# A change to a kernel

A Trainium2 kernel in raw Bass. Each change is traced through the code before it is run; then its result is given, and at the end why.

## The inputs

From the reference program:

~~~python
D_MODEL = 1024
BATCH = 1
SEQ = 512
DEPTH = 1
MEM_LEN = 256
D_MIX = D_MODEL
SSD_DIM = D_MIX // 2
SSD_HEAD_DIM = 64
SSD_HEADS = SSD_DIM // SSD_HEAD_DIM
SSD_GROUPS = 2
SSD_STATE = 64
CONV_K = 4
CHUNK = 128
SB_DIM = D_MIX - SSD_DIM
SB_HEAD_DIM = 64
SB_HEADS = SB_DIM // SB_HEAD_DIM
Q_BLOCK = 128
XA_HEADS = 4
XA_HEAD_DIM = 128
XA_DIM = XA_HEADS * XA_HEAD_DIM
D_FF = 4 * D_MODEL
EPS = 1e-5
GN = SSD_GROUPS * SSD_STATE
CONV_DIM = SSD_DIM + 2 * GN
IN_DIM = SSD_DIM + CONV_DIM + SSD_HEADS + 3 * SB_DIM
DEPTH_2 = 2
CHUNK_2 = 64
N_META = 16
N_MIXERS = 2
EPS_2 = 1e-6
GLA_HEADS = 4
GLA_KEY = D_MODEL // 2
GLA_DK = GLA_KEY // GLA_HEADS
GLA_DV = D_MODEL // GLA_HEADS
GLA_GATE_RANK = 16
GLA_TAU = 16.0
GLA_IN = 2 * GLA_KEY + 2 * D_MODEL
ATT_HEADS = 8
ATT_HEAD_DIM = D_MODEL // ATT_HEADS
KV_LATENT = 256
IDX_HEADS = 8
IDX_DIM = 64
TOPK_MAX = 256
DSA_IN = ATT_HEADS * ATT_HEAD_DIM + KV_LATENT + IDX_HEADS * IDX_DIM + IDX_DIM + IDX_HEADS
REL_BUCKETS = 32
def setup_inputs(seed=0):
    out = dict(first_inputs(seed))
    for name, value in second_inputs(seed + 1).items():
        if name != "x":
            out[name + "_2"] = value
    return out
def setup_inputs(seed=0):
    import zlib
    import numpy as np
    out = dict(_drawn_inputs(seed))
    spreads = {}
    factors = {'norm_xa_g': 8.0, 'norm_mem_g': 6.289, 'dsa_g_kv_2': 4.302}
    for name, (base, spread) in spreads.items():
        noise = np.random.default_rng([zlib.crc32(name.encode()), seed]).standard_normal(out[name].shape)
        drawn = base * np.exp(spread * noise) if base else spread * noise
        out[name] = __import__('jax').numpy.asarray(drawn.astype(out[name].dtype))
    for name, factor in factors.items():
        out[name] = (out[name] * factor).astype(out[name].dtype)
    return out
~~~

## The kernel

This version passes the check below. Parts that the changes do not touch are left out, as marked.

~~~python
from contextlib import ExitStack
import numpy as np
import concourse.bass as bass
from concourse import mybir
F32 = mybir.dt.float32
F32R = mybir.dt.float32r
ALU = mybir.AluOpType
ACT = mybir.ActivationFunctionType
AX = mybir.AxisListType
P = 128
D = 1024
KD = D // P
# ... lines 13 to 25 left out
UNIT = 2048
# ... lines 27 to 30 left out
def swiglu_layers(n, tokens):
    rows = []
    for part, tiles in zip("abc", (8, 8, 6)):
        rows += [(f"up{n}{part}", tiles, 8, 2, tokens, False), (f"dn{n}{part}", 4, tiles, 2, tokens, False)]
    return rows
LAYERS = [
# ... lines 37 to 44 left out
    *swiglu_layers(0, T2),
    ("kw", 1, 8, 1, T2, False), ("qi", 2, 8, 2, S1, False), ("c", 1, 8, 2, T2, False),
    ("aq", 4, 8, 2, S1, False), ("dk", 1, 2, 8, T2, False), ("dv", 1, 2, 5, T2, True),
    ("a_out", 4, 8, 2, S1, False),
# ... lines 49 to 55 stand in the diff
        self.name, self.units, self.kc, self.tpu, self.n, self.token_major = row
        self.unit0, self.tile0 = unit0, tile0
        self.tiles_end = tile0 + self.units * self.tpu
        self.last = row is LAYERS[-1]
        self.quads = QUADS.get(self.name, ())
        self.unrolled = self.name.startswith(("ff1", "up"))
    def tile(self, j, m, i):
        n = self.tile0 + j * self.tpu + m
        return n % 2, n // 2 + i * self.tpu, n + 2 * i * self.tpu
# ... lines 65 to 76 left out
def places(rows):
    out, at = {}, 0
    for name, n in rows:
        out[name] = (at, n)
        at += n
    return out, at
def bucket_runs():
# ... lines 84 to 91 left out
    return [(s, e, int(b[s])) for s, e in zip(cuts[:-1], cuts[1:])], len(rel)
def build(nc, weights, x_t, mem_t, meta_t, cols, consts, w_a2b, rel_t, rel_dram, w_sums, out):
# ... lines 94 to 96 left out
    with ctx:
        def sb(name, shape, dt=F32, scope=ctx):
            return scope.enter_context(nc.sbuf_tensor(name, shape, dt))
# ... lines 100 to 102 left out
        def sem(name):
            if name not in sems:
                sems[name] = ctx.enter_context(nc.semaphore(name))
            return sems[name]
        h = sb("h", [P, KD, T2])
        w_raw = sb("w_raw", [P, 2, UNIT])
# ... lines 109 to 198 left out
        k_all = sb("k_all", [P, KD, T2], scope=after_v)
        p_t = sb("p_t", [P, 2, 4, S1], scope=after_v)
        after_v.close()
# ... lines 202 to 209 stand in the diff
        vt_raw_scope.close()
        vt_lo = sb("vt_lo", [P, 4, 4, HALF], F32R, scope=quad_scope)
        quad_scope.close()
# ... lines 213 to 238 left out
        seen_bias = sb("seen_bias", [P, 2, sum(META + P * n for n in range(1, 5))], scope=phase)
# ... lines 240 to 248 left out
        def link(eng, ins):
            name = f"{eng.engine.name}_chain"
            chains[name] = chains.get(name, 0) + 1
            ins.then_inc(sem(name), 1)
            eng.wait_ge(sem(name), chains[name])
# ... lines 254 to 259 left out
        def one(t, k, a, b):
            return t[:, bass.ds(k, 1), a:b].rearrange("p a n -> p (a n)")
# ... lines 262 to 267 left out
        quad_units = [L.unit0 + u for L in layer.values() for u in L.quads]
        quad_seq = {u: q for q, u in enumerate(quad_units)}
# ... lines 270 to 277 left out
        def w_block(t, unit, a, b):
            return t[:, unit % 2, a * BLOCK_W:b * BLOCK_W]
        def quad_rows(run, t, a, b):
            units = [layer[run[0]].unit0 + u for u in run[1]]
            if t is w_sums:
                t = t[quad_seq[units[0]]:quad_seq[units[-1]] + 1]
            else:
                t = t[units[0]:units[-1] + 1:units[1] - units[0] if len(units) > 1 else 1]
            return t[:, :, a * BLOCK_W:b * BLOCK_W].rearrange("q p n -> p q n")
        def sums_made(group):
            return 16 * sum(len(SUM_RUNS[g]) for g in list(SUM_RUNS)[0:list(SUM_RUNS).index(group) + 1])
        def pool_quad_base(pool, group, *parts):
            for run in SUM_RUNS[group]:
                if run[0][3] in parts:
                    pool.dma_start(quad_rows(run, w_sums, 0, 4), quad_rows(run, weights, 0, 4))\
                        .then_inc(sem("sum_base"), 16)
        def pool_quad_pairs(pool, group):
            pool.wait_ge(sem("sum_base"), sums_made(group))
            for run in SUM_RUNS[group]:
                pool.dma_start(quad_rows(run, w_sums, 3, 4), quad_rows(run, weights, 0, 1), accum_op=ALU.add)\
                    .then_inc(sem("sum_s1"), 16)
                pool.dma_start(quad_rows(run, w_sums, 0, 1), quad_rows(run, weights, 1, 2), accum_op=ALU.add)\
                    .then_inc(sem("sum_s3"), 16)
        def pool_quad_triples(pool, group):
            pool.wait_ge(sem("sum_s1"), sums_made(group))
            for run in SUM_RUNS[group]:
                pool.dma_start(quad_rows(run, w_sums, 1, 2), quad_rows(run, w_sums, 3, 4), accum_op=ALU.add)\
                    .then_inc(sem("sum_s2"), 16)
        def pool_quad_fours(pool, group):
# ... lines 307 to 310 left out
            for run in SUM_RUNS[group]:
                pool.dma_start(quad_rows(run, w_sums, 2, 3), quad_rows(run, w_sums, 1, 2), accum_op=ALU.add)\
                    .then_inc(sem("sum_s4"), 16)
        def sp_unit(sp, unit):
            s, q = unit % 2, quad_seq.get(unit)
            if unit > 1:
                sp.wait_ge(sem("w_lo_ready"), unit - 1)
            if q is None:
                sp.dma_start(w_raw[:, s, :], weights[unit]).then_inc(sem(f"w_loaded{s}"), 16)
                return
# ... lines 321 to 327 stand in the diff
            sp.wait_ge(sem("sum_s4"), made)
            sp.dma_start(w_sum[:, :], w_sums[q][:, 0:3 * BLOCK_W]).then_inc(sem("quad_sums"), 16)
        def quad_hi(act, unit, part, tiles_before):
            q = quad_seq[unit]
            if part == 0:
                act.wait_ge(sem("lin_done"), tiles_before)
                act.wait_ge(sem(f"w_loaded{unit % 2}"), 16 * (unit // 2 + 1))
                nc.scalar.activation(w_block(w_hi, unit, 1, 2), w_block(w_raw, unit, 1, 2), ACT.Copy)\
                    .then_inc(sem("quad_w_hi"), 1)
            elif part == 1:
# ... lines 338 to 354 stand in the diff
            dve.wait_ge(sem("quad_w_hi"), 3 * q + part + 1)
            nc.vector.tensor_tensor(w_block(w_lo, unit, a, b), w_block(w_raw, unit, a, b),
                                    w_block(w_hi, unit, a, b).bitcast(F32), ALU.subtract)\
                .then_inc(sem("quad_w_lo"), 1)
        def for_units(eng, L, body, peel=False):
# ... lines 360 to 369 left out
        def split_width(unit, i):
            if isinstance(i, int):
                L = [L for L in layer.values() if L.unit0 <= unit + 2 * i][-1]
# ... lines 373 to 375 left out
        def split_hi(act, unit, i, tiles_before):
# ... lines 377 to 381 left out
            nc.scalar.activation(w_hi[:, s, 0:n], w_raw[:, s, 0:n], ACT.Copy).then_inc(sem("w_hi_ready"), 1)
        def split_lo(dve, unit, i, does):
            s = unit % 2
            dve.wait_ge(sem("w_hi_ready"), unit + 1 + 2 * i)
            n = split_width(unit, i)
            does.tensor_tensor(w_lo[:, s, 0:n], w_raw[:, s, 0:n], w_hi[:, s, 0:n].bitcast(F32),
                               ALU.subtract).then_inc(sem("w_lo_ready"), 1)
        def next_hi(act, L, j, i):
            if L.last and 2 * i + j == L.units - 1:
                return
            split_hi(act, L.unit0 + j + 1, i, L.tile(j, 0, i)[2])
        def next_lo(dve, L, j, i, does=nc.vector):
# ... lines 394 to 401 left out
        def pe_first_unit(pe, L, hi, lo, N):
            w = [t[:, 0, :].rearrange("p (k n) -> p k n", k=L.kc) for t in (w_hi, w_lo)]
            pe.wait_ge(sem("w_hi_ready"), 1)
# ... lines 405 to 418 left out
        def pe_linear(pe, L, hi, lo, first=0, ready=None, after=None, k_banks=1, between=None, first_unit=0):
            def unit(j, i):
# ... lines 421 to 424 left out
                pe.wait_ge(sem("w_lo_ready"), L.unit0 + j + 1 + 2 * i)
# ... lines 426 to 433 left out
                for m in range(L.tpu):
                    slot, before, _ = L.tile(j, m, i)
                    if not isinstance(before, int) or before:
                        pe.wait_ge(sem(f"lin_taken{slot}"), before)
# ... lines 438 to 470 left out
        def act_evacuate(act, L, tile, after=None):
            def unit(j, i):
                next_hi(act, L, j, i)
                for m in range(L.tpu):
                    do_at(after, 2 * i + j, m)
                    slot, _, n = L.tile(j, m, i)
                    act.wait_ge(sem("lin_done"), n + 1)
                    tile(j, i, m, slot).then_inc(sem(f"lin_taken{slot}"), 1)
            for_units(act, L, unit, after is not None)
        def act_splits(act, L, after=None):
# ... lines 481 to 485 left out
        def dve_splits(dve, L, does=nc.vector, after=None):
# ... lines 487 to 494 left out
        def dve_evacuate(dve, L, tile, after=None):
            def unit(j, i):
# ... lines 497 to 499 left out
                for m in range(L.tpu):
                    slot, _, n = L.tile(j, m, i)
                    dve.wait_ge(sem("lin_done"), n + 1)
                    tile(j, i, m, slot).then_inc(sem(f"lin_taken{slot}"), 1)
# ... lines 504 to 506 left out
        def dve_residual(dve, L, scale=None, N=None, after=None, scale2=None, after_first=None, splits_from=0):
            base = KD * residual_layers.index(L.name)
            def unit(j, i):
# ... lines 510 to 513 left out
                for m in range(L.tpu):
                    slot, before, n = L.tile(j, m, i)
# ... lines 516 to 518 left out
                    if scale is None:
                        nc.vector.tensor_tensor(ht, ht, psum_tile(slot, L.n), ALU.add)\
                            .then_inc(sem(f"lin_taken{slot}"), 1)
                        dve.wait_ge(sem(f"lin_taken{slot}"), before + 1)
                        nc.vector.engine_nop().then_inc(sem("h_added"), 1)
                    elif scale2 is not None:
                        halves = tmp[:, 2, 0:L.n], tmp[:, 3, 0:L.n]
                        nc.vector.tensor_tensor(halves[0], lin[slot][:, 0, 0:L.n], scale, ALU.mult)
                        nc.vector.tensor_tensor(halves[1], lin[slot][:, 1, 0:L.n], scale2, ALU.mult)\
                            .then_inc(sem(f"lin_taken{slot}"), 1)
                        dve.wait_ge(sem(f"lin_taken{slot}"), before + 1)
# ... lines 530 to 532 left out
                    else:
                        out_t = like_psum(tmp[:, 2 + par, 0:L.n], L.n)
                        nc.vector.tensor_tensor(out_t, psum_tile(slot, L.n), like_psum(scale, L.n), ALU.mult)\
                            .then_inc(sem(f"lin_taken{slot}"), 1)
                        dve.wait_ge(sem(f"lin_taken{slot}"), before + 1)
# ... lines 538 to 544 left out
        def act_residual(act, L, N, after=None, splits_from=0):
# ... lines 546 to 594 left out
        def dve_quad_operand(dve, N, j):
# ... lines 596 to 599 left out
            nc.vector.tensor_tensor(vt_lo[:, 1:4, j, 0:hf], vt_raw[:, 1:4, j, 0:hf],
                                    vt_hi[:, 1:4, j, 0:hf].bitcast(F32), ALU.subtract).then_inc(sem("quad_lo"), 1)
# ... lines 602 to 605 left out
        def act_squares(act, N, t, par):
            for q in range(len(N.slots)):
                before = t * len(N.slots) + q
                slot = q if len(N.slots) == 2 else par
                act.wait_ge(sem("square_added"), N.added0 + before - 1)
                nc.scalar.activation(tmp[:, slot, 0:N.n], N.tile(t), ACT.Square,
                                     scale=N.square_scale(t) if q else 1.0).then_inc(sem("square"), 1)
        def dve_operand(dve, N, t):
            dve.wait_ge(sem("operand_hi"), N.tiles0 + t + 1)
            nc.vector.scalar_tensor_tensor(N.lo(t), N.tile(t), N.gain(t), N.hi(t).bitcast(F32),
                                           ALU.mult, ALU.subtract).then_inc(sem("operand_lo"), 1)
        def pool_squares(pool, N, sums_before):
# ... lines 618 to 621 left out
            with pool.Fori(0, N.k * len(N.slots) // 2) as i:
                for s in range(2):
                    before = 2 * i + s
                    pool.wait_ge(sem("square_added"), N.added0 + before)
                    pool.wait_ge(sem("square"), N.squares0 + before + 1)
# ... lines 627 to 634 left out
        TOKEN_SUMS = 300
        def pe_squares(pe, N):
            pe.wait_ge(sem("square_added"), N.added0 + N.k * len(N.slots))
            for q, slot in enumerate(reversed(N.slots)):
# ... lines 639 to 646 left out
                for x, (t0, _) in enumerate(N.tokens):
                    at = (0 if N.n + N.first == T2 else 1, TOKEN_SUMS + x)
# ... lines 649 to 709 left out
            def sem(self, what):
                return sem(f"norm_{what}")
# ... lines 712 to 749 left out
        def dve_norm(dve, N):
            N.wait(dve, "root", 1)
            link(dve, nc.vector.reciprocal(rstd[:, 0:N.n], rstd[:, 0:N.n]))
            def lo(k):
                N.wait(dve, "hi", k + 1)
                nc.vector.tensor_tensor(N.lo(k), tmp[:, 2 + k % 2, 0:N.n], N.hi(k).bitcast(F32),
                                        ALU.subtract).then_inc(N.sem("ready"), 1)
            for k in range(N.k):
# ... lines 758 to 766 left out
                ins = nc.vector.scalar_tensor_tensor(t, N.tiles(k), N.gain(k), rstd[:, 0:N.n],
                                                     ALU.mult, ALU.mult)
                if N.times is not None:
                    link(dve, ins)
                    ins = nc.vector.tensor_tensor(t, t, N.times(k), ALU.mult)
# ... lines 772 to 809 left out
        Z, XBC, DT, Q, K, V = (layer[n] for n in ("z", "xbc", "dt", "q", "k", "v"))
        XK, XV, WA, WB, XQ, XO = (layer[n] for n in ("xk", "xv", "w_out_a", "w_out_b", "xq", "xo"))
        def act_projections(act):
# ... lines 813 to 819 left out
            def softplus():
                slot, before, _ = DT.tile(0, 0, 0)
                act.wait_ge(sem(f"lin_taken{slot}"), before + 1)
# ... lines 823 to 854 left out
        def dve_projections(dve):
            def scaled(t):
                return nc.vector.tensor_tensor(t, t, scale_d[:, 0:S1], ALU.mult)
            def conv(t):
                slot, before, _ = XBC.tile(t // 2 % 2, t % 2, t // 4)
                dve.wait_ge(sem(f"lin_taken{slot}"), before + 1)
# ... lines 861 to 880 left out
            slot, _, n = DT.tile(0, 0, 0)
            dve.wait_ge(sem("lin_done"), n + 1)
            nc.vector.tensor_tensor(dt_row[:, 1, :], lin[slot][0:8, 0, :], scale_d[0:8, 0:S1], ALU.mult)\
                .then_inc(sem(f"lin_taken{slot}"), 1)
# ... lines 885 to 1045 left out
        def dve_ssd_out(dve, c):
# ... lines 1047 to 1055 left out
            else:
                for g in range(2):
                    r = slice(64 * g, 64 * g + 64)
                    ins = nc.vector.tensor_tensor(
# ... lines 1060 to 1063 left out
            nc.vector.engine_nop().then_inc(sem("ssd_state"), 1)
# ... lines 1065 to 1095 left out
        def pool_sb_other(pool, hd):
            own, other, s = sb_halves(hd)
            pool.wait_ge(sem("sb_hi"), hd + 1)
            nc.gpsimd.tensor_copy(sb_k[s][other, 0, :], sb_k[s][own, 0, :]).then_inc(sem("sb_other"), 1)
# ... lines 1100 to 1104 left out
        def pool_stick_zeros(pool):
            pool.wait_ge(sem("dt_tok_ready"), 1)
            for hd in range(2):
                _, other, s = sb_halves(hd)
                nc.gpsimd.memset(sb_k[s][other, 1, :].bitcast(F32), 0.0).then_inc(sem("sb_zeros"), 1)
# ... lines 1110 to 1112 left out
        def sb_logits(pe, hd):
# ... lines 1114 to 1117 left out
            _, _, s = sb_halves(hd)
# ... lines 1119 to 1351 left out
        def pe_cross(pe):
            w_unit = XQ.unit0
            def query(t):
                unit, m = w_unit + t // 2, t % 2
                w = [x[:, unit % 2, :].rearrange("p (k n) -> p k n", k=KD) for x in (w_hi, w_lo)]
                slot, before, _ = XQ.tile(t // 2, m, 0)
                pe.wait_ge(sem("w_lo_ready"), unit + 1)
                pe.wait_ge(sem(f"lin_taken{slot}"), before)
# ... lines 1360 to 1366 left out
            def logits(hd):
                slot, before, _ = XQ.tile(hd // 2, hd % 2, 0)
                pe.wait_ge(sem(f"lin_taken{slot}"), before + 1)
# ... lines 1370 to 1392 left out
            def output(t, heads):
                unit, m = XO.unit0 + t // 4, t % 4
                w = [x[:, unit % 2, :].rearrange("p (k n) -> p k n", k=4) for x in (w_hi, w_lo)]
                slot, before, _ = XO.tile(t // 4, m, 0)
                pe.wait_ge(sem("w_lo_ready"), unit + 1)
                pe.wait_ge(sem(f"lin_taken{slot}"), before)
# ... lines 1399 to 1466 left out
        def dve_cross(dve):
            def taken(t):
                slot, _, n = XQ.tile(t // 2, t % 2, 0)
                dve.wait_ge(sem("lin_done"), n + 1)
                nc.vector.tensor_tensor(xq_t[:, t, :], lin[slot][:, 0, :], scale_d[:, 0:S1], ALU.mult)\
                    .then_inc(sem(f"lin_taken{slot}"), 1)
# ... lines 1473 to 1506 left out
            split_lo(dve, XO.unit0 + 1, 0, nc.vector)
            output_lo(2)
            output_lo(3)
        u_hi, u_lo = x_hi, x_lo
        hidden0, made = {}, 0
        for row in LAYERS:
            if row[0].startswith(("ff1", "up")):
# ... lines 1514 to 1520 left out
        def quad_done(L, t, product):
            return 6 * quad_seq[L.unit0 + t] + quad_order(L).index(product) + 1
        def pe_quad_unit(pe, L, t):
            n, hf, unit = L.n, L.n // 2, L.unit0 + t
            q, s = quad_seq[unit], unit % 2
# ... lines 1526 to 1528 left out
            for name in quad_order(L):
# ... lines 1530 to 1532 left out
                if bank is lins:
                    pe.wait_ge(sem(f"lin_taken{b // 2}"), taken[b // 2])
                elif q:
                    pe.wait_ge(sem("quad_top"), q)
# ... lines 1537 to 1543 stand in the diff
                        kk, x0 = {"p1": (k, 0), "p2": (4 + k, 0), "p3": (4 + k, hf)}[name]
                        x = [v[:, kk, x0:x0 + hf] for v in (v_hi, v_lo)]
                    else:
                        x = [v[:, ("p5", "p4", "p6", "p7").index(name), k, 0:hf] for v in (vt_hi, vt_lo)]
# ... lines 1548 to 1561 left out
        def act_quad_copy(act, L, t):
            hf = L.n // 2
            wait_product(act, L, t, "p1")
            nc.scalar.activation(tmp[:, 0, hf:2 * hf], aux[:, 0, 0:hf], ACT.Copy).then_inc(sem("quad_copy"), 1)
        def dve_quad_top(dve, L, t):
            hf = L.n // 2
            wait_product(dve, L, t, "p6")
            dve.wait_ge(sem("quad_copy"), quad_seq[L.unit0 + t] + 1)
            nc.vector.tensor_tensor(tmp[:, 0:2, 0:hf], spread_row(tmp[:, 0, hf:2 * hf]), aux[:, 1:3, 0:hf], ALU.add)\
                .then_inc(sem("quad_top"), 1)
        def dve_quad_mid(dve, L, t):
            unit, hf, n = L.unit0 + t, L.n // 2, L.n
            wait_product(dve, L, t, "p5")
            dve.wait_ge(sem("quad_top"), quad_seq[unit] + 1)
            nc.vector.tensor_tensor(tmp[:, 0:2, hf:n], spread_row(tmp[:, 0, 0:hf]), lins[:, 1:3, 0:hf], ALU.subtract)\
                .then_inc(sem("quad_mid"), 1)
        def dve_quad_second_row(dve, L, t):
            unit, hf, n = L.unit0 + t, L.n // 2, L.n
            wait_product(dve, L, t, "p4")
            dve.wait_ge(sem("quad_mid"), quad_seq[unit] + 1)
            return nc.vector.tensor_tensor(tmp[:, 2, 0:n].rearrange("p (x n) -> p x n", x=2),
                                           lins[:, 0:2, 0:hf], spread_row(tmp[:, 1, hf:n]), ALU.subtract)
        def dve_quad_first_row(dve, L, t):
            hf, n = L.n // 2, L.n
            wait_product(dve, L, t, "p3")
            dve.wait_ge(sem("quad_mid"), quad_seq[L.unit0 + t] + 1)
            return nc.vector.tensor_tensor(tmp[:, 3, hf:n], tmp[:, 0, hf:n], lins[:, 3, 0:hf], ALU.add)
        def next_quad_hi(act, L, t, *parts):
            for part in parts:
                if t + 1 in L.quads:
                    quad_hi(act, L.unit0 + t + 1, part, L.tile(t % 2, 0, t // 2)[2])
                elif part == 1:
                    next_hi(act, L, t % 2, t // 2)
        def next_quad_lo(dve, L, t, *parts):
            for part in parts:
                if t + 1 in L.quads:
                    quad_lo(dve, L.unit0 + t + 1, part)
                elif part == 1:
                    next_lo(dve, L, t % 2, t // 2)
        UP_SUMS = {0: (0,), 1: (1, 2), 2: (3,)}
        UP_PARTS = {1: (0,), 2: (1, 2)}
        def act_relu2(act, L, after=None):
            base = hidden0[L.name]
            def relu(t, m):
                slot, _, n = L.tile(t % 2, m, t // 2)
                act.wait_ge(sem("lin_done"), n + 1)
                nc.scalar.activation(tmp[:, m, 0:S1], psum_tile(slot, S1), ACT.Relu).then_inc(sem(f"lin_taken{slot}"), 1)
            def high(t, m):
                k = 2 * t + m
                act.wait_ge(sem("u_made"), base + k + 1)
# ... lines 1612 to 1620 stand in the diff
                    high(t - 1, 0)
                    next_quad_hi(act, L, t, 1)
                    high(t - 1, 1)
                else:
                    next_quad_hi(act, L, t, 1)
# ... lines 1626 to 1629 left out
                next_quad_hi(act, L, t, 2, 3)
                if after is not None and t == 0:
                    after()
                for m in range(2):
                    relu(t, m)
                    high(t, m)
            if L.name == "ff1a":
                act_quad_operand(act, l_ff, 3)
            if L.units - 1 in L.quads:
                high(L.units - 1, 0)
                high(L.units - 1, 1)
        def dve_relu2(dve, L, after=None):
            base = hidden0[L.name]
            def squared(t, m):
                slot, before, _ = L.tile(t % 2, m, t // 2)
                r = tmp[:, m, 0:S1]
                dve.wait_ge(sem(f"lin_taken{slot}"), before + 1)
                nc.vector.tensor_tensor(tmp[:, 2 + m, 0:S1], r, r, ALU.mult).then_inc(sem("u_made"), 1)
            def low(t, m):
                k = 2 * t + m
                dve.wait_ge(sem("u_hi"), base + k + 1)
                nc.vector.tensor_tensor(one(u_lo, k, 0, S1), tmp[:, 3 - m if t in L.quads else 2 + m, 0:S1],
# ... lines 1652 to 1668 stand in the diff
                elif t:
                    squared(t - 1, 1)
                next_quad_lo(dve, L, t, 0)
                if t - 1 in L.quads:
                    quad_low(t - 1)
                elif t:
                    low(t - 1, 1)
                next_quad_lo(dve, L, t, 1, 2)
                if t in L.quads:
                    dve_quad_top(dve, L, t)
                    slot, before, _ = L.tile(t % 2, 0, t // 2)
                    dve_quad_mid(dve, L, t)
                    c11 = tmp[:, 1, 0:S1 // 2]
# ... lines 1682 to 1687 stand in the diff
                    if t:
                        dve_quad_operand(dve, l_ff, t - 1)
                    dve_quad_sums(dve, l_ff, t)
# ... lines 1691 to 1694 left out
            if L.units - 1 in L.quads:
# ... lines 1696 to 1701 left out
        def dve_scale2(dve):
            link(dve, nc.vector.tensor_tensor(rstd[:, 0:S1], scale_d[:, 0:S1], scale_d[:, 0:S1], ALU.mult))
        def pe_relu2(pe, part, ready, after):
            up = layer["ff1" + part]
            pe_linear(pe, up, v_hi, v_lo, ready=ready, after=after)
            pe_linear(pe, layer["ff2" + part], u_hi, u_lo,
                      ready=lambda k: pe.wait_ge(sem("u_lo"), hidden0[up.name] + k + 1))
        A1, GQ, GK, GV, GR, GOUT = (layer[n] for n in ("a1", "gq", "gk", "gv", "gr", "g_out"))
        GCHUNK = [(0, 0, META)] + [(1 + c // 2, 64 * (c % 2), 64) for c in range(8)]
        def act_gla_projections(act):
# ... lines 1712 to 1714 left out
            for n, (t0, rows) in enumerate(TOK):
# ... lines 1716 to 1719 left out
                link(act, nc.scalar.activation(t, aux[0:rows, n % 2, :], ACT.Abs))
                link(act, nc.scalar.activation(t, t, ACT.Exp, scale=-1.0))
# ... lines 1722 to 1742 left out
        def dve_gla_projections(dve):
            def first_block_out():
                link(dve, nc.vector.reciprocal(rstd[:, META:T2], rstd[:, META:T2]))
                for t in range(KD):
                    ins = nc.vector.scalar_tensor_tensor(h[:, t, META:T2], h[:, t, META:T2], param("g_fin", t),
# ... lines 1748 to 1767 left out
        def pe_gla_projections(pe):
# ... lines 1769 to 1785 left out
            for n, (t0, rows) in enumerate(TOK):
                c0, cn = (0, 1) if n == 0 else (2 * n - 1, 2)
# ... lines 1788 to 1852 left out
        def act_gates(act):
# ... lines 1854 to 1860 left out
            def silu(t):
                slot, before, _ = GR.tile(t // 2 % 2, t % 2, t // 4)
                act.wait_ge(sem(f"lin_taken{slot}"), before + 1)
# ... lines 1864 to 1906 left out
        def dve_gates(dve):
            def state(c):
# ... lines 1909 to 1911 left out
                for e in range(4):
# ... lines 1913 to 1915 left out
                    else:
                        if e == 0:
                            dve.wait_ge(sem("gla_state"), 4 * c)
                        ins = nc.vector.scalar_tensor_tensor(
# ... lines 1920 to 1933 left out
            for t in range(KD):
# ... lines 1935 to 1942 left out
                slot, _, n = GR.tile(t // 2 % 2, t % 2, t // 4)
                dve.wait_ge(sem("lin_done"), n + 1)
                take(t // 2 % 2, t // 4, t % 2, slot).then_inc(sem(f"lin_taken{slot}"), 1)
# ... lines 1946 to 1952 left out
        def act_swiglu(act, L, after=None):
# ... lines 1954 to 1959 left out
            def high(t):
                act.wait_ge(sem("u_made"), base + t + 1)
                nc.scalar.activation(one(u_hi, t, 0, L.n), tmp[:, 2, 0:L.n], ACT.Copy).then_inc(sem("u_hi"), 1)
            for t in range(L.units):
                next_quad_hi(act, L, t, 0)
                if t - 1 in L.quads:
                    silu(t - 1)
                elif t:
                    high(t - 1)
# ... lines 1969 to 1971 left out
                if t in L.quads:
                    act_quad_copy(act, L, t)
                next_quad_hi(act, L, t, 1)
                if t - 1 in L.quads:
                    high(t - 1)
# ... lines 1977 to 1979 left out
                next_quad_hi(act, L, t, 2, 3)
                if after is not None and t == 0:
                    after()
                if t not in L.quads:
# ... lines 1984 to 1986 left out
            if L.units - 1 in L.quads:
                silu(L.units - 1)
            high(L.units - 1)
        def dve_swiglu(dve, L, after=None):
# ... lines 1991 to 1993 left out
            def gate(t):
                slot, _, n = L.tile(t % 2, 0, t // 2)
                dve.wait_ge(sem("lin_done"), n + 1)
                nc.vector.tensor_tensor(like_psum(tmp[:, 0, 0:L.n], L.n), psum_tile(slot, L.n),
                                        like_psum(scale_d[:, 0:L.n], L.n), ALU.mult)\
                    .then_inc(sem(f"lin_taken{slot}"), 1)
# ... lines 2000 to 2006 stand in the diff
                slot, _, n = L.tile(t % 2, 1, t // 2)
                dve.wait_ge(sem("gate_silu"), silu0 + t + 1)
                if t in L.quads:
                    nc.vector.tensor_tensor(u, tmp[:, 3, 0:L.n], u, ALU.mult).then_inc(sem("u_made"), 1)
                    return
                dve.wait_ge(sem("lin_done"), n + 1)
                nc.vector.tensor_tensor(like_psum(u, L.n), like_psum(tmp[:, 0, 0:L.n], L.n), psum_tile(slot, L.n),
                                        ALU.mult).then_inc(sem("u_made"), 1)
# ... lines 2015 to 2022 stand in the diff
                    quad_gate(t - 1)
                next_quad_lo(dve, L, t, 0)
                if t:
                    made(t - 1)
                if t - 1 in L.quads:
                    next_quad_lo(dve, L, t, 1)
                    low(t - 1)
                else:
                    if t:
                        low(t - 1)
                    next_quad_lo(dve, L, t, 1)
# ... lines 2034 to 2038 left out
                if t in L.quads:
                    slot, before, _ = L.tile(t % 2, 0, t // 2)
                    dve_quad_top(dve, L, t)
                    dve_quad_mid(dve, L, t)
# ... lines 2043 to 2048 stand in the diff
                elif part_a and t == 2:
                    dve_quad_operand(dve, N, 1)
                gate(t)
                next_quad_lo(dve, L, t, 2, 3)
# ... lines 2053 to 2055 left out
            if L.units - 1 in L.quads:
                quad_gate(L.units - 1)
            made(L.units - 1)
            low(L.units - 1)
        def pe_swiglu(pe, n, N):
# ... lines 2061 to 2066 stand in the diff
                pe_linear(pe, up, v_hi, v_lo, ready=(lambda k: N.wait_operand(pe, k)) if first else None,
                          after={(0, 0): lambda: pe_squares(pe, N)} if first else None)
                pe_linear(pe, layer[f"dn{n}{part}"], u_hi, u_lo, ready=u_ready)
        def act_mlp(act, n, N, next_norm):
            for part in "abc":
                act_swiglu(act, layer[f"up{n}{part}"], (lambda: act_root(act, N)) if part == "a" else None)
# ... lines 2073 to 2076 left out
        def dve_mlp(dve, n, N, next_norm):
            for part in "abc":
                up = layer[f"up{n}{part}"]
                dve_swiglu(dve, up, (lambda: dve_root(dve, N)) if part == "a" else None)
                dve_residual(dve, layer[f"dn{n}{part}"], scale=scale_d[:, 0:up.n],
                             N=next_norm if part == "c" else None)
        KW, QI, C_, AQ, DK, DV, AOUT = (layer[n] for n in ("kw", "qi", "c", "aq", "dk", "dv", "a_out"))
        TILES = (1, 2, 3, 4)
        KEYS = [META + P * n for n in range(5)]
        BLOCK = [(0, META)] + [(META + P * i, P) for i in range(4)]
# ... lines 2087 to 2129 left out
        def dve_index(dve):
# ... lines 2131 to 2136 left out
            for step, (n, hd) in enumerate(STEPS):
# ... lines 2138 to 2141 left out
                else:
                    dve.wait_ge(sem("index_added"), step)
                    ins = nc.vector.scalar_tensor_tensor(s, r, w, s, ALU.mult, ALU.add)
# ... lines 2145 to 2190 left out
        def pool_attend(pool):
# ... lines 2192 to 2197 left out
            for hd in range(HEADS):
                pool.wait_ge(sem(f"bias_loaded{hd % 2}"), 16 * (hd // 2 + 1))
                for n in TILES:
# ... lines 2201 to 2204 left out
                    at = REL0 - BLOCK[n][0]
# ... lines 2206 to 2352 left out
        def act_dsa_projections(act):
            next_hi(act, KW, 0, 0)
            act_root(act, l_mix1)
            slot, before, n = KW.tile(0, 0, 0)
# ... lines 2357 to 2359 left out
            act.wait_ge(sem(f"lin_taken{slot}"), before + 1)
            nc.scalar.activation(ki_hi[:, :], ki_t[:, :], ACT.Copy).then_inc(sem("ki_hi"), 1)
            for u in range(2):
                next_hi(act, QI, u, 0)
                for m in range(2):
                    t = 2 * u + m
                    slot, _, n = QI.tile(u, m, 0)
# ... lines 2367 to 2370 left out
        def dve_dsa_projections(dve):
            next_lo(dve, KW, 0, 0)
            dve_root(dve, l_mix1)
            slot, _, n = KW.tile(0, 0, 0)
            dve.wait_ge(sem("lin_done"), n + 1)
            dve.wait_ge(sem("wi_row"), 1)
            for r in (0, 64):
                ins = nc.vector.tensor_tensor(half(ki_t[r:r + 64, :]), lin[slot][0:64, :, 0:HALF],
                                              half(scale_d[0:64, :]), ALU.mult)
            ins.then_inc(sem(f"lin_taken{slot}"), 1)
# ... lines 2381 to 2391 left out
        def dve_latent(dve, m):
            slot, _, n = C_.tile(0, m, 0)
            dve.wait_ge(sem("lin_done"), n + 1)
            nc.vector.tensor_tensor(half(c_t[:, m, :]), psum_tile(slot, T2), half(scale_d[:, :]), ALU.mult)\
                .then_inc(sem(f"lin_taken{slot}"), 1)
# ... lines 2397 to 2451 left out
        def _(sp):
            sp.dma_start(w_raw[:, 0, :], weights[0]).then_inc(sem("w_loaded0"), 16)
            for t in range(0, KD, 2):
                sp.dma_start(h[:, t:t + 2, META:T2], x_t[:, t:t + 2, :]).then_inc(sem(f"x_loaded{t}"), 16)
            sp.dma_start(cst[:, :, :], consts).then_inc(sem("consts_loaded"), 16)
            sp.dma_start(w_raw[:, 1, :], weights[1]).then_inc(sem("w_loaded1"), 16)
            sp.dma_start(h[:, :, 0:META], meta_t).then_inc(sem("meta_loaded"), 16)
            for unit in range(2, n_units):
                sp_unit(sp, unit)
            for t in range(0, KD, 2):
                sp.wait_ge(sem("out_ready"), t + 2)
                sp.dma_start(out[:, t:t + 2, :], h[:, t:t + 2, META:T2]).then_inc(sem("out_written"), 16)
            sp.wait_ge(sem("out_written"), 16 * KD // 2)
        @block.scalar
        def _(act):
# ... lines 2467 to 2508 left out
        def _(pool):
# ... lines 2510 to 2547 left out
        def _(dve):
# ... lines 2549 to 2605 left out
        def _(pe):
# ... lines 2607 to 2644 left out
def pack_weights(a):
# ... lines 2646 to 2658 left out
    for r, part in zip(range(0, 4096, 1024), "abcd"):
# ... lines 2660 to 2667 left out
    def swiglu(n):
        up, down = a["ffn_w_in_2"][n], a["ffn_w_out_2"][n]
# ... lines 2670 to 2714 left out
def kernel(**inputs):
    import concourse.bacc as bacc
    from concourse.bass_utils import run_bass_kernel_spmd
    a = {k: np.asarray(v) for k, v in inputs.items()}
    arrays = {
        "weights": pack_weights(a),
        "x_t": feature_major(a["x"][0]), "mem_t": feature_major(a["mem"][0]),
        "meta_t": feature_major(a["meta_2"]), "cols": pack_columns(a), "consts": constants(),
        "w_a2b": np.concatenate([a["gla_w_a2_2"][0], a["gla_b_a_2"]], 0),
# ... lines 2724 to 2730 stand in the diff
    out = nc.dram_tensor("out_t", (P, KD, S1), F32, kind="ExternalOutput").ap()
    w_sums = nc.dram_tensor("weight_sums", (sum(len(at) for at in QUADS.values()), P, UNIT), F32).ap()
    build(nc, *args, rel_dram, w_sums, out)
# ... lines 2734 to 2736 left out
~~~

## The check

Each version is built for the chip and then run in the instruction-level simulator with its race detector on. The run must end, and the outputs must be finite and agree with the reference within bounds. A version can fail by a data race, a semaphore race, a deadlock, NaN or inf, wrong values, a read of memory that it has not written, or a refusal by the build. The simulator fills memory that was never written with NaN and refuses most reads of bytes that still belong to an earlier tile.

## Change 1, to the kernel above

~~~diff
--- before.py
+++ after.py
@@ -49,7 +49,8 @@
     *swiglu_layers(1, S1),
 ]
 QUADS = {"ff1b": (1, 3), "ff1c": (1, 3), "ff1d": (1, 3),
-         **{f"up{n}{part}": at for n in range(2) for part, at in zip("abc", ((3, 5, 7), (1, 3, 5, 7), (1, 3, 5)))}}
+         **{f"up{n}{part}": at for n in range(2)
+            for part, at in zip("abc", ((3, 4, 6, 7), (1, 2, 3, 5, 6, 7), (1, 2, 4, 5)))}}
 BLOCK_W = 512
 class Linear:
     def __init__(self, row, unit0, tile0):
@@ -202,8 +203,8 @@
         sb("v_place", [P, 2, KD, T2])
         quad_scope = ExitStack()
         w_sum = sb("w_sum", [P, 3 * BLOCK_W], scope=quad_scope)
-        ws_hi = sb("ws_hi", [P, 3 * BLOCK_W], F32R, scope=quad_scope)
-        ws_lo = sb("ws_lo", [P, 3 * BLOCK_W], F32R, scope=quad_scope)
+        ws_hi = sb("ws_hi", [P, 2, 3 * BLOCK_W], F32R, scope=quad_scope)
+        ws_lo = sb("ws_lo", [P, 2, 3 * BLOCK_W], F32R, scope=quad_scope)
         vt_hi = sb("vt_hi", [P, 4, 4, HALF], F32R, scope=quad_scope)
         vt_raw_scope = ExitStack()
         vt_raw = sb("vt_raw", [P, 4, 4, HALF], scope=vt_raw_scope)
@@ -321,7 +322,7 @@
             made = sums_made(quad_layer[unit][0:3])
             sp.dma_start(w_raw[:, s, BLOCK_W:], weights[unit][:, BLOCK_W:]).then_inc(sem(f"w_loaded{s}"), 16)
             sp.wait_ge(sem("sum_s1"), made)
-            sp.dma_start(w_raw[:, s, 0:BLOCK_W], w_sums[q][:, 3 * BLOCK_W:]).then_inc(sem("quad_s1"), 16)
+            sp.dma_start(w_raw[:, s, 0:BLOCK_W], w_sums[q][:, 3 * BLOCK_W:]).then_inc(sem(f"quad_s1_{s}"), 16)
             if q:
                 sp.wait_ge(sem("w_lo_ready"), quad_units[q - 1] + 1)
             sp.wait_ge(sem("sum_s3"), made)
@@ -338,17 +339,17 @@
                 nc.scalar.activation(w_block(w_hi, unit, 2, 4), w_block(w_raw, unit, 2, 4), ACT.Copy)\
                     .then_inc(sem("quad_w_hi"), 1)
             elif part == 2:
-                act.wait_ge(sem("quad_s1"), 16 * (q + 1))
+                act.wait_ge(sem(f"quad_s1_{unit % 2}"), 16 * sum(u % 2 == unit % 2 for u in quad_units[0:q + 1]))
                 nc.scalar.activation(w_block(w_hi, unit, 0, 1), w_block(w_raw, unit, 0, 1), ACT.Copy)\
                     .then_inc(sem("quad_w_hi"), 1)
             else:
                 act.wait_ge(sem("quad_sums"), 16 * (q + 1))
-                nc.scalar.activation(ws_hi[:, :], w_sum[:, :], ACT.Copy).then_inc(sem("w_hi_ready"), 1)
+                nc.scalar.activation(ws_hi[:, q % 2, :], w_sum[:, :], ACT.Copy).then_inc(sem("w_hi_ready"), 1)
         def quad_lo(dve, unit, part):
             q = quad_seq[unit]
             if part == 3:
                 dve.wait_ge(sem("w_hi_ready"), unit + 1)
-                nc.vector.tensor_tensor(ws_lo[:, :], w_sum[:, :], ws_hi[:, :].bitcast(F32), ALU.subtract)\
+                nc.vector.tensor_tensor(ws_lo[:, q % 2, :], w_sum[:, :], ws_hi[:, q % 2, :].bitcast(F32), ALU.subtract)\
                     .then_inc(sem("w_lo_ready"), 1)
                 return
             a, b = ((1, 2), (2, 4), (0, 1))[part]
@@ -1537,7 +1538,7 @@
                 for k in range(4):
                     c0 = {"p1": 512, "p2": 1024, "p4": 1536, "p5": 0, "p7": 0, "p6": 512, "p3": 1024}[name] + k * P
                     if name in ("p7", "p6", "p3"):
-                        w = [x[:, c0:c0 + P] for x in (ws_hi, ws_lo)]
+                        w = [x[:, q % 2, c0:c0 + P] for x in (ws_hi, ws_lo)]
                     else:
                         w = [x[:, s, c0:c0 + P] for x in (w_hi, w_lo)]
                     if name in ("p1", "p2", "p3"):
@@ -1612,9 +1613,17 @@
                 nc.scalar.activation(one(u_hi, k, 0, S1), tmp[:, 3 - m if t in L.quads else 2 + m, 0:S1], ACT.Copy)\
                     .then_inc(sem("u_hi"), 1)
             for t in range(L.units):
-                if t in L.quads:
+                if t in L.quads and t - 1 not in L.quads:
                     act_quad_copy(act, L, t)
                     next_quad_hi(act, L, t, 0, 1, 2, 3)
+                    continue
+                if t in L.quads:
+                    next_quad_hi(act, L, t, 0)
+                    high(t - 1, 0)
+                    act_quad_copy(act, L, t)
+                    next_quad_hi(act, L, t, 1)
+                    high(t - 1, 1)
+                    next_quad_hi(act, L, t, 2, 3)
                     continue
                 next_quad_hi(act, L, t, 0)
                 if t - 1 in L.quads:
@@ -1652,17 +1661,21 @@
                                         one(u_hi, k, 0, S1).bitcast(F32), ALU.subtract).then_inc(sem("u_lo"), 1)
             def quad_squared(t):
                 slot, before, _ = L.tile(t % 2, 0, t // 2)
+                other, other_before, _ = L.tile(t % 2, 1, t // 2)
                 for m in range(2):
-                    if m == 1:
-                        dve_quad_second_row(dve, L, t).then_inc(sem("quad_last"), 1)
-                        dve.wait_ge(sem("quad_last"), quad_seq[L.unit0 + t] + 1)
+                    if m == 1 and t + 1 in L.quads:
+                        dve_quad_second_row(dve, L, t).then_inc(sem(f"lin_taken{other}"), 1)
+                        dve.wait_ge(sem(f"lin_taken{other}"), other_before + 1)
+                    elif m == 1:
+                        link(dve, dve_quad_second_row(dve, L, t))
                     r = tmp[:, 2, 0:S1] if m else tmp[:, 3, S1 // 2:S1]
                     nc.vector.scalar_tensor_tensor(r, r, 0.0, r, ALU.max, ALU.mult).then_inc(sem("u_made"), 1)
             def quad_low(t):
                 for m in range(2):
                     low(t, m)
                 dve.wait_ge(sem("u_lo"), base + 2 * t + 2)
-                nc.vector.engine_nop().then_inc(sem(f"lin_taken{L.tile(t % 2, 1, t // 2)[0]}"), 1)
+                if t + 1 not in L.quads:
+                    nc.vector.engine_nop().then_inc(sem(f"lin_taken{L.tile(t % 2, 1, t // 2)[0]}"), 1)
             for t in range(L.units):
                 if t - 1 in L.quads:
                     quad_squared(t - 1)
@@ -1682,6 +1695,7 @@
                     nc.vector.scalar_tensor_tensor(tmp[:, 3, 0:S1 // 2], c11, 0.0, c11, ALU.max, ALU.mult)
                     dve_quad_first_row(dve, L, t).then_inc(sem(f"lin_taken{slot}"), 1)
                     dve.wait_ge(sem(f"lin_taken{slot}"), before + 1)
+                    next_quad_lo(dve, L, t, 3)
                     continue
                 next_quad_lo(dve, L, t, 3)
                 if L.name == "ff1a":
@@ -2000,7 +2014,12 @@
                 dve.wait_ge(sem(f"lin_taken{slot}"), L.tile(t % 2, 0, t // 2)[1] + 1)
                 nc.vector.engine_nop().then_inc(sem("gate_made"), 1)
             def quad_gate(t):
-                link(dve, dve_quad_first_row(dve, L, t))
+                slot, before, _ = L.tile(t % 2, 1, t // 2)
+                if t + 1 in L.quads:
+                    dve_quad_first_row(dve, L, t).then_inc(sem(f"lin_taken{slot}"), 1)
+                    dve.wait_ge(sem(f"lin_taken{slot}"), before + 1)
+                else:
+                    link(dve, dve_quad_first_row(dve, L, t))
                 nc.vector.tensor_tensor(tmp[:, 3, hf:L.n], tmp[:, 3, hf:L.n], scale_d[:, hf:L.n], ALU.mult)\
                     .then_inc(sem("gate_made"), 1)
             def made(t):
@@ -2015,8 +2034,12 @@
             def low(t):
                 slot, before, _ = L.tile(t % 2, 1, t // 2)
                 dve.wait_ge(sem("u_hi"), base + t + 1)
-                nc.vector.tensor_tensor(one(u_lo, t, 0, L.n), u, one(u_hi, t, 0, L.n).bitcast(F32), ALU.subtract)\
-                    .then_inc(sem(f"lin_taken{slot}"), 1)
+                made_lo = nc.vector.tensor_tensor(one(u_lo, t, 0, L.n), u, one(u_hi, t, 0, L.n).bitcast(F32),
+                                                  ALU.subtract)
+                if t in L.quads and t + 1 in L.quads:
+                    link(dve, made_lo)
+                    return
+                made_lo.then_inc(sem(f"lin_taken{slot}"), 1)
                 dve.wait_ge(sem(f"lin_taken{slot}"), before + 1)
             for t in range(L.units):
                 if t - 1 in L.quads:
@@ -2043,6 +2066,7 @@
                     nc.vector.tensor_tensor(tmp[:, 3, 0:hf], tmp[:, 1, 0:hf], scale_d[:, 0:hf], ALU.mult)
                     dve_quad_second_row(dve, L, t).then_inc(sem(f"lin_taken{slot}"), 1)
                     dve.wait_ge(sem(f"lin_taken{slot}"), before + 1)
+                    next_quad_lo(dve, L, t, 2, 3)
                     continue
                 if part_a and t == 1:
                     dve_quad_operand(dve, N, 0)
@@ -2061,6 +2085,7 @@
             for part in "abc":
                 up = layer[f"up{n}{part}"]
                 def u_ready(k, up=up):
+                    k = k + 1 if k in up.quads and k + 1 in up.quads else k
                     slot, before, _ = up.tile(k % 2, 1, k // 2)
                     pe.wait_ge(sem(f"lin_taken{slot}"), before + 1)
                 first = part == "a"
@@ -2724,7 +2749,7 @@
         "rel_t": a["rel_bias_2"].T,
     }
     arrays = {k: np.ascontiguousarray(v) for k, v in arrays.items()}
-    nc = bacc.Bacc("TRN2", target_bir_lowering=False, num_devices=1)
+    nc = bacc.Bacc("TRN2", target_bir_lowering=False, num_devices=1, dynamic_dma_scratch_size=4096)
     args = [nc.dram_tensor(f"in_{k}", v.shape, mybir.dt.from_np(v.dtype), kind="ExternalInput").ap()
             for k, v in arrays.items()]
     rel_dram = nc.dram_tensor("rel_by_distance", (8, P, T2 + P - 1), F32).ap()
~~~

### Trace

1. Hunks in order.
 - `QUADS`: up parts become (3,4,6,7), (1,2,3,5,6,7), (1,2,4,5). The ff1 lists stay (1,3). Adjacent quad units appear for the first time.
 - `ws_hi`, `ws_lo`: a second slot each, indexed by `q % 2` in hi, lo and the PE operand.
 - `quad_s1` becomes `quad_s1_{s}`, and ACT waits for a count per parity.
 - `act_relu2`: new branch for adjacent quads.
 - `quad_squared`, `quad_low`: `quad_last` gives way to `link`, or to an early `lin_taken`.
 - Both DVE quad branches gain `next_quad_lo` before `continue`.
 - `quad_gate`, `low`, `u_ready`: `lin_taken` of slot 1 moves from `low` to `quad_gate` inside a chain.
 - `dynamic_dma_scratch_size=4096`.

2. `quad_rows` slices `units[0]:units[-1]+1:units[1]-units[0]`. Does (3,4,6,7) break it? As one run the weights slice has step 1 and gives units 3 to 7, five rows against four in `w_sums`, and the build would refuse it. Cut into (3,4),(6,7), both sides have two rows. The lines that make `SUM_RUNS` are left out. The printed code has `for run in SUM_RUNS[group]`, a count `len(SUM_RUNS[g])`, and a case for `len(units) > 1 else 1`. No old list has length one, so that case fits a general cutter into equal steps. The new lists cut into (3,4),(6,7); (1,2,3),(5,6,7); (1,2),(4,5). This stays the first residual risk. If the runs are cut, `sums_made` follows the run count for base, s1, s3 and s4 alike.

3. Space. Each of the two tensors grows from 3·512·4 = 6144 to 12288 bytes, so 12288 bytes in all. The Trainium skill's SBUF page puts the descriptor scratch at 16 KiB a partition; 16384 − 4096 = 12288. If the argument counts bytes per partition, the growth is exactly paid for. Is 4096 enough for the rings? A three-unit sum DMA covers 128·3 rows, no more than the old four-unit run needed. Other Pool DMAs are partly left out, and the builder's ring limit is not shown, so no failure follows.

4. `w_raw` and `quad_s1`. Take up b, units 1, 2, 3. SP loads unit u after `w_lo_ready >= u - 1`, which means unit u−2 is finished with that slot. Units 1 and 2 can have their s1 loads in flight together, on separate parities. The next load on the same parity waits for `w_lo_ready` of unit u−2, which comes after that unit's part 2 consumed its s1. ACT's wait, `16 * sum(u % 2 == unit % 2 ...)`, counts exactly the loads on that semaphore, the current one included. No later increment can fill the count early.

5. `w_sum` has one slot. SP waits `w_lo_ready >= quad_units[q - 1] + 1` before refilling it. That is the previous part 3 lo, which itself waited for the ACT read through `w_hi_ready`. So `quad_sums` never has two loads in flight. Does this stall for ever in a chain? Part 3 lo of unit t is issued in DVE iteration t−1. For t in a chain it comes from the added `next_quad_lo(dve, L, t, 2, 3)` before `continue`. SP is therefore released before ACT needs the sums of t+1 in iteration t.

6. `ws_hi` slot reuse. Writing for unit t+1 (q) overwrites quad q−2, whose unit is at most t−1. Part 0 waits `lin_done` for `L.tile(t % 2, 0, t // 2)[2]`, all tiles before unit t, so the reader is done. One slot would have collided with unit t; two do not. DVE's `ws_lo` follows through `w_hi_ready`. PE selects `q % 2` of its own q. Where PE posts `lin_done` inside a quad is left out; the `w_hi` slot reuse rests on the same count.

7. PSUM release in a chain, units 1 and 2. `dve_quad_mid` reads `lins` 1 and 2, `second_row` reads 0 and 1 and posts `lin_taken` slot 0, and `first_row` reads 3. `quad_gate(1)`, at DVE iteration 2, posts slot 1 with `first_row`. Banks 2 and 3 then have no remaining reader: mid came earlier and was waited on through `quad_mid`. PE waits `lin_taken{b // 2}` before banks of unit 2, and `quad_top >= q` before aux. Top(1) waited for `quad_copy`, so aux 0 is read too.

8. Does the slot-1 count stay one per unit? In a chain `quad_gate` adds it and `low` returns after `link`. At a chain end `quad_gate` links and `low` adds it. For (1,2,3): unit 1 from the gate, unit 2 from the gate, unit 3 from `low`. Each waits `before + 1`, and `before` rises by one per unit. The count agrees.

9. `u_ready` read `lin_taken` as "u_lo made". For k=1 it now waits on unit 2's slot-1 count, posted by `quad_gate(2)` at iteration 3. `low(1)` ran in iteration 2 and was linked. For k=2 it waits on unit 3, posted by `low(3)` in iteration 4, after `low(2)` in iteration 3. For k=3, 4 is no quad, so it waits on its own count. At the ends, 7 in part b and 5 in part c use the final `low`. No read precedes its write.

10. `tmp` in a chain at t+1. `act_quad_copy(t+1)` writes `tmp[:, 0, hf:2 * hf]`, which `first_row(t)` reads. ACT runs `silu(t - 1)` (here unit t) first; the deciding wait inside `silu` is left out, but `quad_gate` posts `gate_made` after the first row is waited on. `tmp` 3, first half, is rewritten after `made(t)` on DVE, which waited `gate_silu`. `tmp` 2 is rewritten by `second_row(t+1)` after `low(t)`, which waited `u_hi`, so ACT's `high(t)` read is done. Row 1's second half was last read by `second_row(t)`, which DVE waited on.

11. Deadlock at iteration t+1: DVE order is `quad_gate(t)`, lo part 0, `made(t)`, lo part 1, `low(t)`, top(t+1). ACT order is hi part 0, `silu(t)`, `act_quad_copy(t+1)`, hi part 1, `high(t)`, hi parts 2 and 3. Lo part 1 waits for hi part 1, which waits for p1 of t+1. PE's p1 needs `quad_top` of t and the weights; both come earlier on DVE. For a chain's last unit, part 1 is `next_lo`, and the same order holds.

12. ff1: with quads (1,3) no `t + 1 in L.quads` case arises for a quad t. The new ACT branch keeps the old one at t=1 and t=3. `link(dve, dve_quad_second_row(dve, L, t))` waits for completion as `quad_last` did. The added part-3 lo does nothing there, since `next_quad_lo` acts for a non-quad only at `part == 1`. Part a keeps its first quad at 3, after the operand calls printed at t=1 and t=2.

13. Aliasing: the quad scope is 12288 bytes longer, so `vt_hi` and `vt_raw` move up and may cover other bytes of later-declared phases. The tensors after `quad_scope.close()` are mostly left out; no conflict can be shown.

14. Weighing: no printed line gives a race, a wrong count or a cycle. The riskiest new access is PE's read of `u_lo` for a chained quad, closed by `k = k + 1 if k in up.quads and k + 1 in up.quads else k` together with `link(dve, made_lo)`. The remaining risk is a refusal from unseen `SUM_RUNS` or from the exact space fit, then aliasing. The forecast is a pass.

Verdict before the run: it passes the check (chance of passing: 73 in 100).

### Result

The version passed the check.

## Why change 1 passed

A near version failed with a semaphore race:

~~~text
SemaphoreRace: Activation (I-1846) waits for semaphore $110 quad_s1 >= 112, which can be met by SP (I-246) (incremented it to 112) and also by SP (I-254) (incremented it to 128): on hardware the wait may pass after either.
~~~

From that version to this one:

~~~diff
--- before.py
+++ after.py
@@ -323,5 +323,5 @@
             sp.dma_start(w_raw[:, s, BLOCK_W:], weights[unit][:, BLOCK_W:]).then_inc(sem(f"w_loaded{s}"), 16)
             sp.wait_ge(sem("sum_s1"), made)
-            sp.dma_start(w_raw[:, s, 0:BLOCK_W], w_sums[q][:, 3 * BLOCK_W:]).then_inc(sem("quad_s1"), 16)
+            sp.dma_start(w_raw[:, s, 0:BLOCK_W], w_sums[q][:, 3 * BLOCK_W:]).then_inc(sem(f"quad_s1_{s}"), 16)
             if q:
                 sp.wait_ge(sem("w_lo_ready"), quad_units[q - 1] + 1)
@@ -340,5 +340,5 @@
                     .then_inc(sem("quad_w_hi"), 1)
             elif part == 2:
-                act.wait_ge(sem("quad_s1"), 16 * (q + 1))
+                act.wait_ge(sem(f"quad_s1_{unit % 2}"), 16 * sum(u % 2 == unit % 2 for u in quad_units[0:q + 1]))
                 nc.scalar.activation(w_block(w_hi, unit, 0, 1), w_block(w_raw, unit, 0, 1), ACT.Copy)\
                     .then_inc(sem("quad_w_hi"), 1)
~~~

The change first puts quad units side by side, as in `(3, 4, 6, 7)`. For unit u, SP waits `w_lo_ready >= u - 1`, so unit u−2 is finished but unit u−1 may not be. Two s1 loads can therefore be outstanding before ACT consumes the first.

The three ff1 lists give q = 0 to 5, so q = 6 and 7 are units 3 and 4 of the first up part. With one `quad_s1`, ACT's wait for q = 6 is 16·7 = 112, and the load for q = 7 raises the same semaphore to 128. The near version's message names exactly 112 and 128. That the pair is these two units is likely; the ids alone do not say so.

The rule comes from the message, where the wait "can be met by" either increment. The Trainium skill's DMA page agrees: two DMAs in flight on one semaphore can fill a count early.

`sem(f"quad_s1_{s}")` separates the neighbours, and the sum over `quad_units[0:q + 1]` counts one parity only. The next load of that parity follows `w_lo_ready` of unit u−2, posted after its s1 was read. The old kernel had no adjacent quads, so units two apart were already ordered by that wait. The simulator pass settles nothing about a chip, where this was not run.

The trace in hindsight. Step 4 decided the point the near version broke on: both neighbours' loads in flight, separate parities, and same-parity loads ordered by `w_lo_ready`. Step 14 ranked the `u_lo` read as riskiest, which steps 8 and 9 closed from printed lines. Step 2 rested on the left-out `SUM_RUNS` and guessed at its cutting; step 11 rested on the left-out `quad_order` for what p1 needs; steps 6, 10 and 13 noted further left-out lines. The run settles that the build accepts the sums and the space, 12288 bytes more for the two tensors, and that no conflict from the moved addresses shows in the simulator.

To carry over. When a change lets two consecutive units each have a DMA in flight, check every completion semaphore they share: where the later increment is ordered neither after the wait for the earlier one nor after the increments that wait counts, give each in-flight slot its own, and make the wait count only that slot's loads.
